# A change to a kernel

A Trainium2 kernel in Tile. Each change is traced through the code before it is run; then its result is given, and at the end why.

## The inputs

From the reference program:

~~~python
D_MODEL = 1024
BATCH = 1
SEQ = 512
DEPTH = 1
LN_EPS = 1e-5
RMS_EPS = 1e-6
GLA_HEADS = 4
GLA_DK = D_MODEL // 2
GLA_DV = D_MODEL
GLA_HK = GLA_DK // GLA_HEADS
GLA_HV = GLA_DV // GLA_HEADS
GLA_GATE_RANK = 16
GLA_TAU = 16.0
GLA_CHUNK = 64
MLA_HEADS = 8
MLA_Q_RANK = 384
MLA_KV_RANK = 256
MLA_NOPE = 128
MLA_ROPE = 64
MLA_V = 128
MLA_QK = MLA_NOPE + MLA_ROPE
ROPE_THETA = 10000.0
Q_BLOCK = 128
D_FF = 4 * D_MODEL
N_BRANCH = 2
DEEPNORM_ALPHA = (2.0 * DEPTH) ** 0.25
DEEPNORM_BETA = (8.0 * DEPTH) ** -0.25
IN_SPLITS = (GLA_DK, GLA_DK, GLA_DV, GLA_DV, GLA_GATE_RANK, MLA_Q_RANK, MLA_KV_RANK + MLA_ROPE, N_BRANCH * D_MODEL)
D_IN = sum(IN_SPLITS)
kernel_name = 'hybrid_gla_mla_deepnorm_block'
~~~

The reference program's inputs, by name, type and shape:

~~~text
x: float32 [1, 512, 1024]
positions: int32 [1, 512]
ln_in_g: float32 [1024]
ln_in_b: float32 [1024]
w_in: float32 [1, 1024, 5840]
w_gla_a2: float32 [1, 16, 512]
b_gla_a2: float32 [1, 512]
gla_norm_g: float32 [1, 1024]
w_o_gla: float32 [1, 1024, 1024]
q_a_norm_g: float32 [1, 384]
w_q_b: float32 [1, 384, 1536]
kv_a_norm_g: float32 [1, 256]
w_kv_b: float32 [1, 256, 2048]
w_o_mla: float32 [1, 1024, 1024]
b_gate: float32 [1, 2048]
w_out: float32 [1, 1024, 1024]
ln1_g: float32 [1, 1024]
ln1_b: float32 [1, 1024]
w_ff1: float32 [1, 1024, 4096]
w_ff2: float32 [1, 4096, 1024]
ln2_g: float32 [1, 1024]
ln2_b: float32 [1, 1024]
~~~

## The kernel

This version passes the check below.

~~~python
import math
from contextlib import ExitStack
import numpy as np
import concourse.bass as bass
import concourse.tile as tile
from concourse import mybir
from concourse._compat import with_exitstack
F32 = mybir.dt.float32
F32R = mybir.dt.float32r
BF = mybir.dt.bfloat16
I32 = mybir.dt.int32
U8 = mybir.dt.uint8
AF = mybir.ActivationFunctionType
ALU = mybir.AluOpType
AX = mybir.AxisListType
P = 128
T = 512
D = 1024
NT = T // P
NK = D // P
LN_EPS = 1e-5
RMS_EPS = 1e-6
GH = 4
HV = 256
MH = 8
QR = 384
KVR = 256
NOPE = 128
ROPE = 64
HQ = NOPE + ROPE
DFF = 4 * D
ALPHA = 2.0 ** 0.25
C_Q, C_K, C_V, C_R, C_A, C_G = 0, 512, 1024, 2048, 3072, 3792
LAT = 720
LQ = 16
LKV = 400
LKR = 656
MAGIC = 12582912.0
TWO_PI_1 = 6.28125
TWO_PI_2 = 0.0019350051879882812
TWO_PI_3 = 2.0 * math.pi - TWO_PI_1 - TWO_PI_2
PI_F = float(np.nextafter(np.float32(math.pi), np.float32(0.0)))
LEVELS = (1, 2, 4, 8, 16, 32, 64)
PACK_A = P + 2 * NK
PACK_B = 3 + 2 + NK + GH + 2 * NK + 2 * NK + P + 32
@with_exitstack
def tile_hybrid_block(ctx: ExitStack, tc: tile.TileContext, I, out, dbg=None):
    nc = tc.nc
    dbg = dbg or {}
    consts = ctx.enter_context(tc.tile_pool(name="consts", bufs=1))
    wp = ctx.enter_context(tc.tile_pool(name="wp", bufs=3))
    pa = ctx.enter_context(tc.tile_pool(name="pa", bufs=32))
    pb = ctx.enter_context(tc.tile_pool(name="pb", bufs=22))
    sm = ctx.enter_context(tc.tile_pool(name="sm", bufs=4))
    pm = ctx.enter_context(tc.tile_pool(name="pm", bufs=4, space=bass.MemoryType.PSUM))
    px = ctx.enter_context(tc.tile_pool(name="px", bufs=4, space=bass.MemoryType.PSUM))
    uid = [0]
    def nm(s):
        uid[0] += 1
        return f"{s}_{uid[0]}"
    def A(shape, dt=F32, n="a"):
        return pa.tile(shape, dt, tag="A", name=nm(n))
    def B(shape, dt=F32, n="b"):
        return pb.tile(shape, dt, tag="B", name=nm(n))
    def S(shape, dt=F32, n="s"):
        return sm.tile(shape, dt, tag=n, name=nm(n))
    def MM(n="mm"):
        return pm.tile([P, T], F32, tag="mm", name=nm(n))
    def PX(shape=(P, T), dt=F32, n="px"):
        return px.tile(list(shape), dt, tag="px", name=nm(n))
    def f(ap):
        return ap.bitcast(F32)
    act = nc.scalar.activation
    vtt = nc.vector.tensor_tensor
    vts = nc.vector.tensor_scalar
    stt = nc.vector.scalar_tensor_tensor
    gtt = nc.gpsimd.tensor_tensor
    mm = nc.tensor.matmul
    def bcast_row(name):
        t = A([P, D], F32, "bc")
        src = I[name]
        nc.scalar.dma_start(t, bass.AP(tensor=src.tensor, offset=src.offset, ap=[[0, P], [1, D]]))
        return t
    def split(src, hi, lo, scale=None):
        if scale is None:
            act(hi, src, AF.Copy)
            vtt(lo, src, f(hi), op=ALU.subtract)
        else:
            act(hi, src, AF.Copy, scale=scale)
            stt(lo, src, scale, f(hi), op0=ALU.mult, op1=ALU.subtract)
    ca = consts.tile([P, PACK_A], F32, name="ca")
    nc.scalar.dma_start(ca, I["c_pack_a"])
    xt = []
    def load_x(*tts):
        for tt in tts:
            t = A([P, D], F32, "x")
            for c in (slice(0, T), slice(T, D)) if tt == 0 else (slice(0, D),):
                nc.sync.dma_start(t[:, c], I["x"][tt * P:(tt + 1) * P, c])
            xt.append(t)
    load_x(0, 1)
    ident = ca[:, 0:P]
    g_in = ca[:, P:P + NK]
    b_in = ca[:, P + NK:P + 2 * NK]
    mhalf = consts.tile([P, 8], F32, name="mhalf")
    nc.vector.memset(mhalf, -0.5)
    identr = consts.tile([P, P], F32R, name="identr")
    identb = consts.tile([P, P], BF, name="identb")
    negb = consts.tile([P, P], BF, name="negb")
    stream = []
    st = {"dma": 0, "spl": 0}
    DMA_AHEAD, SPLIT_AHEAD = 2, 1
    def plan(name, c0, n, k_lo=0, k_hi=None, heads=None, res=False):
        w = I[name]
        K = w.shape[0] // P
        k_hi = K if k_hi is None else k_hi
        idx = []
        for k0 in range(k_lo, k_hi, 2):
            nk = min(2, k_hi - k0)
            if heads is None:
                src = w.rearrange("(k p) n -> p k n", p=P)
                dmas = [(slice(0, nk), src[:, k0:k0 + nk, c0:c0 + n], None)]
            else:
                hw, h0, nh = heads
                src = w.rearrange("(k p) (h c) -> p k h c", p=P, c=hw)
                cw = n // nh
                dmas = [(kk, src[:, k0 + kk, h0:h0 + nh, c0:c0 + cw], cw) for kk in range(nk)]
            idx.append(len(stream))
            stream.append({"dmas": dmas, "nk": nk, "n": n, "res": res})
        return {"idx": idx, "nk": k_hi - k_lo}
    def pump(i):
        while st["dma"] < min(len(stream), i + 1 + DMA_AHEAD):
            e = stream[st["dma"]]
            raw = wp.tile([P, 2, T], F32, tag="wraw", name=nm("wraw"))
            for sl, src, cw in e["dmas"]:
                dst = raw[:, sl, :e["n"]]
                if cw is not None:
                    dst = dst.rearrange("p (h c) -> p h c", c=cw)
                nc.sync.dma_start(dst, src)
            e["raw"] = raw
            st["dma"] += 1
        while st["spl"] < min(len(stream), i + 2 + SPLIT_AHEAD):
            e = stream[st["spl"]]
            if st["spl"] > i + SPLIT_AHEAD and not e["res"]:
                break
            nk, n = e["nk"], e["n"]
            if e["res"]:
                hi, lo = A([P, 2, T], F32R, "whr"), A([P, 2, T], F32R, "wlr")
            else:
                hi = wp.tile([P, 2, T], F32R, tag="whi", bufs=2, name=nm("whi"))
                lo = wp.tile([P, 2, T], F32R, tag="wlo", bufs=2, name=nm("wlo"))
            raw = e.pop("raw")
            st["ins"] = act(hi[:, :nk, :n], raw[:, :nk, :n], AF.Copy)
            vtt(lo[:, :nk, :n], raw[:, :nk, :n], f(hi[:, :nk, :n]), op=ALU.subtract)
            e["w"] = (hi, lo)
            st["spl"] += 1
    def weights(pl, k):
        i = pl["idx"][k // 2]
        pump(i)
        hi, lo = stream[i]["w"]
        return hi[:, k % 2, :], lo[:, k % 2, :]
    active = []
    def spawn(g):
        active.append(g)
        return g
    def step(g):
        try:
            next(g)
        except StopIteration:
            active.remove(g)
    WID = [2]
    def tick(width):
        for g in list(active[:width or WID[0]]):
            step(g)
    def finish(*gs):
        while any(g in active for g in gs):
            for g in list(active):
                if g in gs:
                    step(g)
    def gemm_fm(pl, xs, n, evac, width=None, toks=slice(0, T), accs=None):
        na = n // P
        accs = accs or [MM() for _ in range(na)]
        for k in range(pl["nk"]):
            hi, lo = weights(pl, k)
            xh, xl = xs[k][:, 0, toks], xs[k][:, 1, toks]
            first, last = k == 0, k == pl["nk"] - 1
            for a in range(na):
                c = slice(a * P, (a + 1) * P)
                o = accs[a][:, toks]
                mm(o, hi[:, c], xh, start=first, stop=False)
                mm(o, hi[:, c], xl, start=False, stop=False)
                mm(o, lo[:, c], xh, start=False, stop=last)
            if not last:
                tick(width)
        if evac is not None:
            for a in range(na):
                evac(a, accs[a])
                if a == na // 2 - 1:
                    pump(pl["idx"][-1] + 1)
        tick(width)
        return accs
    def gemm_tm(pls, xs, n, evac, width=None, tts=range(NT), guard=None):
        accs = {}
        share = n <= 256 and len(pls) == 1 and len(tts) == NT
        nk = pls[0]["nk"]
        for k in range(nk):
            ws = [weights(pl, k) for pl in pls]
            first, last = k == 0, k == nk - 1
            for tt in tts:
                c = slice(tt * P, (tt + 1) * P)
                xh, xl = xs[k][:, 0, c], xs[k][:, 1, c]
                for j, (hi, lo) in enumerate(ws):
                    if first:
                        if share and tt % 2:
                            accs[tt, j] = accs[tt - 1, j][:, 256:]
                        else:
                            accs[tt, j] = MM()
                    o = accs[tt, j][:, :n]
                    opens = first and not (share and tt % 2)
                    mm(o, xh, hi[:, :n], start=opens, stop=False, skip_group_check=share)
                    mm(o, xh, lo[:, :n], start=False, stop=False, skip_group_check=share)
                    mm(o, xl, hi[:, :n], start=False, stop=last, skip_group_check=share)
            if not last:
                tick(width)
        if guard:
            guard()
        todo = [(tt, j) for tt in tts for j in range(len(pls))]
        for i, (tt, j) in enumerate(todo):
            evac(tt, j, accs[tt, j])
            if i == len(todo) // 2 - 1:
                pump(pls[-1]["idx"][-1] + 1)
        tick(width)
    half = LAT // 2
    PL = {}
    for i in range(2):
        PL["lat", i] = plan("w_in", C_A + i * half, half, res=True)
    PL["q"] = plan("w_in", C_Q, T)
    PL["k"] = plan("w_in", C_K, T)
    for hp in range(2):
        PL["v", hp] = plan("w_in", C_V + hp * T, T)
        PL["r", hp] = plan("w_in", C_R + hp * T, T)
    def plan_qr(g):
        PL["qr", g] = plan("w_q_b", NOPE, 4 * ROPE, heads=(HQ, 4 * g, 4))
    for br in range(2):
        for mb in range(2):
            PL["g", br, mb] = plan("w_in", C_G + br * D + mb * T, T)
        plan_qr(br)
    def plan_pair(pr):
        PL["qn", pr] = plan("w_q_b", 0, 2 * P, heads=(HQ, 2 * pr, 2))
        PL["kn", pr] = plan("w_kv_b", 0, 2 * P, heads=(2 * P, 2 * pr, 2))
        PL["mv", pr] = plan("w_kv_b", P, 2 * P, heads=(2 * P, 2 * pr, 2))
    PL["yg", 0] = plan("w_o_gla", 0, T)
    plan_pair(0)
    PL["yg", 1] = plan("w_o_gla", T, T)
    plan_pair(1)
    plan_pair(2)
    plan_pair(3)
    for mb in range(2):
        PL["ym", mb] = plan("w_o_mla", mb * T, T)
    def plan_zip(key, specs):
        pls = [{"idx": [], "nk": 8} for _ in specs]
        for k0 in range(0, 8, 2):
            for j, (name, c0, kb, res) in enumerate(specs):
                pls[j]["idx"] += plan(name, c0, T, kb + k0, kb + k0 + 2, res=res)["idx"]
        PL[key] = pls
    plan_zip("out", [("w_out", 0, 0, True), ("w_out", T, 0, True)])
    FC = (12, 12, 8)
    fb = 0
    for ci, nb in enumerate(FC):
        for b in range(nb // 4):
            PL["f1", ci, b] = plan("w_ff1", (fb + 4 * b) * P, T, res=(ci == 0 and b == 0))
        if ci < 2:
            for nh in range(2):
                PL["f2", ci, nh] = plan("w_ff2", nh * T, T, fb, fb + nb)
        else:
            plan_zip("f2last", [("w_ff2", 0, fb, True), ("w_ff2", T, fb, True)])
        fb += nb
    def ln_rows(src, dst, mv, on_act=False):
        bst = S([P, 2, 6], F32, "bst")
        for j in range(2):
            nc.vector.bn_stats(bst[:, j, :], src[:, j * T:(j + 1) * T])
        nc.vector.bn_aggr(mv, bst)
        vts(mv[:, 1:2], mv[:, 1:2], LN_EPS, None, op0=ALU.add)
        gtt(mv[:, 1:2], mv[:, 1:2], mhalf[:, 0:1], op=ALU.pow)
        if on_act:
            nmr = S([P, 1], F32, "nmr")
            stt(nmr, mv[:, 0:1], -1.0, mv[:, 1:2], op0=ALU.mult, op1=ALU.mult)
            act(dst, src, AF.Identity, scale=mv[:, 1:2], bias=nmr)
        else:
            vts(dst, src, mv[:, 0:1], mv[:, 1:2], op0=ALU.subtract, op1=ALU.mult)
    def ln_transpose(rows, g, b, outs, hf, alt=False):
        tk = slice(hf * 256, (hf + 1) * 256)
        for k in range(NK):
            if len(outs) <= k:
                outs.append(A([P, 2, T], F32R, "hT"))
            p = MM() if alt and k in (4, 5) else PX()
            for i in range(2):
                nc.tensor.transpose(p[:, i * P:(i + 1) * P], rows[2 * hf + i][:, k * P:(k + 1) * P], ident)
            tmp = B([P, 256], F32, "lnt")
            act(outs[k][:, 0, tk], p[:, :256], AF.Identity, scale=g[:, k:k + 1], bias=b[:, k:k + 1])
            if alt and k % 2:
                act(tmp, p[:, :256], AF.Identity, scale=g[:, k:k + 1], bias=b[:, k:k + 1])
            else:
                vts(tmp, p[:, :256], g[:, k:k + 1], b[:, k:k + 1], op0=ALU.mult, op1=ALU.add)
            yield vtt(outs[k][:, 1, tk], tmp, f(outs[k][:, 0, tk]), op=ALU.subtract)
    mvin = consts.tile([P, NT, 2], F32, name="mvin")
    hT = []
    def ln_in0():
        for tt in range(2):
            ln_rows(xt[tt], xt[tt], mvin[:, tt, :], on_act=tt == 0)
        yield from ln_transpose(xt, g_in, b_in, hT, 0, alt=True)
    pump(-1)
    last_in = list(ln_in0())[6]
    act(identr, ident, AF.Copy)
    act(identb, ident, AF.Copy)
    cb = consts.tile([P, PACK_B], F32, name="cb")
    nc.scalar.dma_start(cb, I["c_pack_b"])
    cut = np.cumsum([0, 3, 2, NK, GH, 2 * NK, NK, NK, P, 32]).tolist()
    qag, kvg, glg, bga, bgt, ln1g, ln1b, neg, invf = [cb[:, cut[i]:cut[i + 1]] for i in range(9)]
    posi = consts.tile([P, NT], I32, name="posi")
    nc.scalar.dma_start(posi, I["positions"].rearrange("(t p) -> p t", p=P))
    lmask = consts.tile([P, len(LEVELS), 64], U8, name="lmask")
    lmi = B([P, len(LEVELS), 64], I32, "lmi")
    nc.scalar.dma_start(lmi, I["c_lmask"])
    wa2 = B([80, T], F32, "wa2")
    nc.gpsimd.memset(wa2, 0.0)
    for i in range(3):
        nc.scalar.dma_start(wa2[32 * i:32 * i + 16, :], I["w_gla_a2"])
    hbg = consts.tile([P, 2 * NK], F32, name="hbg")
    cs2 = consts.tile([P, NT, ROPE], F32, name="cs2")
    sn2 = consts.tile([P, NT, ROPE], F32, name="sn2")
    def prep():
        with tc.issue_after(last_in.ins):
            vts(hbg, bgt, 0.5, None, op0=ALU.mult)
            nc.vector.tensor_copy(negb, neg)
            nc.vector.tensor_copy(lmask, lmi)
        posf = consts.tile([P, NT], F32, name="posf")
        with tc.issue_after(last_in.ins):
            nc.vector.tensor_copy(posf, posi)
        ang = B([P, NT, 32], F32, "ang")
        for tt in range(NT):
            vts(ang[:, tt, :], invf, posf[:, tt:tt + 1], None, op0=ALU.mult)
        yield
        angs = []
        for sh in (0.0, 0.25):
            kq = B([P, NT, 32], F32, "kq")
            vts(kq, ang, 1.0 / (2.0 * math.pi), sh, op0=ALU.mult, op1=ALU.add)
            vts(kq, kq, MAGIC, None, op0=ALU.add)
            vts(kq, kq, MAGIC, None, op0=ALU.subtract)
            r = B([P, NT, 32], F32, "rr")
            stt(r, kq, -TWO_PI_1, ang, op0=ALU.mult, op1=ALU.add)
            stt(r, kq, -TWO_PI_2, r, op0=ALU.mult, op1=ALU.add)
            stt(r, kq, -TWO_PI_3, r, op0=ALU.mult, op1=ALU.add)
            vts(r, r, sh * 2.0 * math.pi, PI_F, op0=ALU.add, op1=ALU.min)
            vts(r, r, -PI_F, None, op0=ALU.max)
            angs.append(r)
            yield
        act(sn2[:, :, 32:], angs[0], AF.Sin)
        act(cs2[:, :, :32], angs[1], AF.Sin)
        nc.vector.tensor_copy(cs2[:, :, 32:], cs2[:, :, :32])
        vts(sn2[:, :, :32], sn2[:, :, 32:], -1.0, None, op0=ALU.mult)
        yield
    def rope(src, cs, sn, dst, tmp, tmp2):
        vtt(tmp, src, cs, op=ALU.mult)
        vtt(tmp2[..., 0:32], src[..., 32:64], sn[..., 0:32], op=ALU.mult)
        vtt(tmp2[..., 32:64], src[..., 0:32], sn[..., 32:64], op=ALU.mult)
        gtt(dst, tmp, tmp2, op=ALU.add)
    lat = [None] * NT
    def ev_lat(i):
        def e(a, j, ps):
            if lat[a] is None:
                lat[a] = A([P, LAT], F32, "lat")
            if (a + i) % 2 == 0:
                nc.vector.tensor_copy(lat[a][:, i * half:(i + 1) * half], ps[:, :half])
            else:
                act(lat[a][:, i * half:(i + 1) * half], ps[:, :half], AF.Copy)
        return e
    QK = [None] * GH
    def ev_q(a, ps):
        QK[a] = A([P, 2, T], F32, "qk")
        act(QK[a][:, 1, :], ps, AF.Copy, scale=P ** -0.5)
    def ev_k(a, ps):
        nc.vector.tensor_copy(QK[a][:, 0, :], ps)
    qlT, ckT, GL, KKs = [], [], [], []
    aT = B([80, T], F32R, "aT")
    wa = B([80, T], F32R, "wa")
    def rms_T(c0, n, g, outs):
        ss = S([P, NT], F32, "ss")
        for tt in range(NT):
            j = B([P, T], F32, "sqj")
            with tc.issue_after(st["ins"].ins):
                act(j[:, :n], lat[tt][:, c0:c0 + n], AF.Square, accum_out=ss[:, tt:tt + 1])
        vts(ss, ss, 1.0 / n, RMS_EPS, op0=ALU.mult, op1=ALU.add)
        rs = S([P, NT], F32, "rs")
        gtt(rs, ss, mhalf[:, :NT], op=ALU.pow)
        yield
        for tt in range(NT):
            vts(lat[tt][:, c0:c0 + n], lat[tt][:, c0:c0 + n], rs[:, tt:tt + 1], None, op0=ALU.mult)
        yield
        for k in range(n // P):
            p = PX()
            for tt in range(NT):
                nc.tensor.transpose(p[:, tt * P:(tt + 1) * P], lat[tt][:, c0 + k * P:c0 + (k + 1) * P], ident)
            yield
            o = A([P, 2, T], F32R, "latT")
            split(p, o[:, 0, :], o[:, 1, :], scale=g[:, k:k + 1])
            outs.append(o)
    t_ln = [None]
    def latents():
        p = PX()
        for tt in range(NT):
            nc.tensor.transpose(p[:16, tt * P:(tt + 1) * P], lat[tt][:, 0:16], ident)
        act(wa, wa2, AF.Copy)
        vtt(wa[64:80], wa2[64:80], f(wa[64:80]), op=ALU.subtract)
        act(aT, wa2, AF.Copy, scale=0.0)
        yield
        for i in (0, 2):
            act(aT[32 * i:32 * i + 16], p[:16, :], AF.Copy)
        at = B([16, T], F32, "at")
        vtt(at, p[:16, :], f(aT[0:16]), op=ALU.subtract)
        nc.vector.tensor_copy(aT[32:48], at)
        yield
        azs = []
        for h in range(GH):
            z = PX()
            mm(z, wa[:, h * P:(h + 1) * P], aT, start=True, stop=True)
            az = B([P, T], F32, "az")
            last = act(az, z, AF.Abs, bias=bga[:, h:h + 1])
            g = B([P, T], F32, "g")
            vts(g, z, bga[:, h:h + 1], 0.0, op0=ALU.add, op1=ALU.min)
            azs.append(az)
            GL.append(g)
            if h % 2 == 1:
                yield
        with tc.issue_after(last.ins):
            for h in range(GH):
                last = act(azs[h], azs[h], AF.Exp, scale=-1.0)
        yield
        with tc.issue_after(last.ins):
            for h in range(GH):
                last = act(azs[h], azs[h], AF.Ln, bias=1.0)
        t_ln[0] = last
        for h in range(GH):
            gtt(GL[h], GL[h], azs[h], op=ALU.subtract)
        yield
    def latents2():
        yield from rms_T(LQ, QR, qag, qlT)
        yield from rms_T(LKV, KVR, kvg, ckT)
        kr = B([P, NT, ROPE], F32, "kr")
        kt1 = B([P, NT, ROPE], F32, "kt1")
        kt2 = B([P, NT, ROPE], F32, "kt2")
        for tt in range(NT):
            rope(lat[tt][:, LKR:LKR + ROPE], cs2[:, tt, :], sn2[:, tt, :], kr[:, tt, :], kt1[:, tt, :], kt2[:, tt, :])
        yield
        krh = B([P, NT, 2, ROPE], F32R, "krh")
        krl = B([P, NT, ROPE], F32R, "krl")
        for i in range(2):
            act(krh[:, :, i, :], kr, AF.Copy)
        vtt(krl, kr, f(krh[:, :, 0, :]), op=ALU.subtract)
        yield
        KK = A([P, 2, T], F32R, "KK")
        p = PX(dt=F32R)
        for tt in range(NT):
            nc.tensor.transpose(p[:, tt * P:(tt + 1) * P], krh[:, tt].rearrange("p a b -> p (a b)"), identr)
        act(KK[:, 0, :], f(p), AF.Copy)
        p = PX(dt=F32R)
        for tt in range(NT):
            nc.tensor.transpose(p[:ROPE, tt * P:(tt + 1) * P], krl[:, tt, :], identr)
        yield
        act(KK[:ROPE, 1, :], f(p[:ROPE]), AF.Copy)
        KKs.append(KK)
    def lr(t2, s):
        v = t2[:, 0, :]
        return bass.AP(tensor=v.tensor, offset=v.offset, ap=[v.ap[0], [2 * s, T // (2 * s)], [T + s, 2], [1, s]])
    def pairs(v, s):
        return v.rearrange("p (n two s) -> p n two s", two=2, s=s)
    Vh = [None] * GH
    Rg = [None] * GH
    ogT = [None] * NK
    def proj_v(hp, guard=None):
        hs = (2 * hp, 2 * hp + 1)
        def e(a, j, ps):
            for i, h in enumerate(hs):
                if Vh[h] is None:
                    Vh[h] = (A([P, NT, HV], F32R, "vh"), A([P, NT, HV], F32R, "vl"))
                split(ps[:, i * HV:(i + 1) * HV], Vh[h][0][:, a, :], Vh[h][1][:, a, :])
        gemm_tm([PL["v", hp]], hT, T, e, guard=guard)
    def proj_r(hp):
        hs = (2 * hp, 2 * hp + 1)
        def e(a, j, ps):
            th = B([P, T], F32, "th")
            act(th, ps, AF.Tanh, scale=0.5)
            for i, h in enumerate(hs):
                if Rg[h] is None:
                    Rg[h] = A([P, NT, HV], F32, "rg")
                stt(Rg[h][:, a, :], th[:, i * HV:(i + 1) * HV], 1.0, ps[:, i * HV:(i + 1) * HV],
                    op0=ALU.add, op1=ALU.mult)
        gemm_tm([PL["r", hp]], hT, T, e)
    SS = [None] * GH
    def gla_levels(h):
        qk = QK[h]
        QK[h] = None
        rp = A([P, 2, T], F32, "rp")
        nc.vector.tensor_copy(rp[:, 1, :], GL[h])
        nc.gpsimd.memset(rp[:, 0, :], 0.0)
        SD = B([P, NT, P], F32, "SD")
        p = PX()
        for tt in range(NT):
            c = slice(tt * P, (tt + 1) * P)
            mm(p[:, c], qk[:, 0, c], qk[:, 1, c], start=True, stop=True)
        yield
        vtt(SD, p.rearrange("p (t i) -> p t i", i=P), ident[:, None, :].to_broadcast([P, NT, P]), op=ALU.mult)
        SDf = SD.rearrange("p t i -> p (t i)")
        s128 = s256 = None
        def vec(s):
            E = B([P, T], F32, "E")
            act(pairs(E, s), lr(rp, s), AF.Exp, scale=1.0 / 16.0)
            M = B([P, T], F32, "M")
            vtt(pairs(M, s), pairs(E, s), lr(qk, s), op=ALU.mult)
            if s < 256:
                Rv, Pv = pairs(rp[:, 0, :], s), pairs(rp[:, 1, :], s)
                n = T // (2 * s)
                gtt(Rv[:, :, 0, :], Rv[:, :, 0, :], Pv[:, :, 1, s - 1:s].to_broadcast([P, n, s]), op=ALU.add)
                gtt(Pv[:, :, 1, :], Pv[:, :, 1, :], Pv[:, :, 0, s - 1:s].to_broadcast([P, n, s]), op=ALU.add)
            return M
        def take(s, p):
            nonlocal s128, s256
            if s <= 64:
                n = 64 // s
                mk = lmask[:, LEVELS.index(s), :].rearrange("p (n s) -> p n s", s=s)
                nc.vector.copy_predicated(
                    SDf.rearrange("p (t n two s) -> p t n two s", t=NT, two=2, s=s)[:, :, :, 1, :],
                    mk[:, None].to_broadcast([P, NT, n, s]),
                    p[:, :256].rearrange("p (t n s) -> p t n s", t=NT, s=s))
            elif s == 128:
                s128 = B([P, 2, 2, P], F32R, "s128")
                split(p[:, :256].rearrange("p (a b) -> p a b", b=P), s128[:, 0], s128[:, 1])
            else:
                s256 = A([P, 2, 2, 2 * P], F32R, "s256")
                split(p.rearrange("p (a b) -> p a b", b=256), s256[:, 0], s256[:, 1])
        s = 1
        M = vec(1)
        yield
        prev = None
        while s < T:
            p = PX()
            if s <= 64:
                for tt in range(NT):
                    c = slice(tt * P, (tt + 1) * P)
                    mm(p[:, tt * 64:(tt + 1) * 64].rearrange("p (n s) -> p n s", s=s), M[:, c],
                       pairs(M[:, c], s)[:, :, 1, :], start=True, stop=True)
            elif s == 128:
                for i in range(2):
                    mm(p[:, i * P:(i + 1) * P], M[:, 2 * i * P:(2 * i + 1) * P],
                       M[:, (2 * i + 1) * P:(2 * i + 2) * P], start=True, stop=True)
            else:
                for j in range(2):
                    mm(p[:, j * 256:(j + 1) * 256], M[:, j * P:(j + 1) * P], M[:, 256:], start=True, stop=True)
            if prev is not None:
                take(*prev)
            prev = (s, p)
            s *= 2
            if s < T:
                M = vec(s)
            yield
        sd = A([P, 2, NT, P], F32R, "sd")
        act(sd[:, 0], SD, AF.Copy)
        gtt(sd[:, 1], SD, f(sd[:, 0]), op=ALU.subtract)
        take(*prev)
        SS[h] = (sd, s128, s256)
        yield
    def gla_out(h):
        while SS[h] is None or Vh[h] is None or Rg[h] is None:
            yield
        sd, s128, s256 = SS[h]
        def blk(j, i, w):
            if i == j:
                return sd[:, w, i, :]
            if j // 2 == i // 2:
                return s128[:, w, j // 2, :]
            return s256[:, w, j, (i - 2) * P:(i - 1) * P]
        vh, vl = Vh[h]
        ss = S([P, NT], F32, "gss")
        ps = []
        for i in range(NT):
            if i % 2 == 0:
                ps.append(PX())
            o = ps[i // 2][:, (i % 2) * HV:(i % 2 + 1) * HV]
            for j in range(i + 1):
                mm(o, blk(j, i, 0), vh[:, j, :], start=j == 0, stop=False)
                mm(o, blk(j, i, 0), vl[:, j, :], start=False, stop=False)
                mm(o, blk(j, i, 1), vh[:, j, :], start=False, stop=j == i)
            sq = B([P, HV], F32, "osq")
            act(sq, o, AF.Square, accum_out=ss[:, i:i + 1])
            if i >= 1:
                yield
        vts(ss, ss, 4.0 / HV, 4.0 * RMS_EPS, op0=ALU.mult, op1=ALU.add)
        rs = S([P, NT], F32, "grs")
        gtt(rs, ss, mhalf[:, :NT], op=ALU.pow)
        yield
        og = [B([P, 2, HV], F32, "og") for _ in range(2)]
        for i in range(NT):
            o = ps[i // 2][:, (i % 2) * HV:(i % 2 + 1) * HV]
            stt(og[i // 2][:, i % 2, :], o, rs[:, i:i + 1], Rg[h][:, i, :], op0=ALU.mult, op1=ALU.mult)
        yield
        for kk in range(2):
            k = 2 * h + kk
            p = PX()
            for tt in range(NT):
                nc.tensor.transpose(p[:, tt * P:(tt + 1) * P], og[tt // 2][:, tt % 2, kk * P:(kk + 1) * P], ident)
            yield
            o = A([P, 2, T], F32R, "ogT")
            split(p, o[:, 0, :], o[:, 1, :], scale=glg[:, k:k + 1])
            ogT[k] = o
    omT = [None] * MH
    STAG = 3
    QS = [None] * MH
    scale = HQ ** -0.5
    def mla_qr(g):
        qst = []
        def ev_qr(a, j, ps):
            src = ps[:, :4 * ROPE].rearrange("p (h c) -> p h c", c=ROPE)
            csb = cs2[:, a, None, :].to_broadcast([P, 4, ROPE])
            snb = sn2[:, a, None, :].to_broadcast([P, 4, ROPE])
            t1 = B([P, 4, ROPE], F32, "rt1")
            t2 = B([P, 4, ROPE], F32, "rt2")
            rope(src, csb, snb, t1, t1, t2)
            q2 = B([P, 4, 2, ROPE], F32R, "q2")
            split(t1, q2[:, :, 0, :], q2[:, :, 1, :], scale=scale)
            qst.append(q2)
        gemm_tm([PL["qr", g]], qlT, 4 * ROPE, ev_qr)
        def tr():
            for h in range(4):
                p = PX(dt=F32R)
                for tt in range(NT):
                    nc.tensor.transpose(p[:, tt * P:(tt + 1) * P], qst[tt][:, h].rearrange("p a b -> p (a b)"), identr)
                yield
                q = B([P, T], F32R, "QS")
                act(q, f(p), AF.Copy)
                QS[4 * g + h] = q
        return spawn(tr())
    def mla_pair(pr):
        vt = [None] * NT
        qn = [None] * 2
        kn = [None] * 2
        def ev_v(a, j, ps):
            t = B([P, 2, 256], F32R, "mv")
            split(ps[:, :256], t[:, 0, :], t[:, 1, :])
            vt[a] = t
        def ev_n(dst, sc):
            def e(a, ps):
                dst[a] = A([P, 2, T], F32R, "qn")
                split(ps, dst[a][:, 0, :], dst[a][:, 1, :], scale=sc)
            return e
        gemm_fm(PL["qn", pr], qlT, 256, ev_n(qn, scale))
        gemm_fm(PL["kn", pr], ckT, 256, ev_n(kn, None))
        return ([spawn(mla_head(2 * pr + a, a, qn[a], kn[a], vt)) for a in range(2)],
                lambda guard=None: gemm_tm([PL["mv", pr]], ckT, 256, ev_v, guard=guard))
    def mla_head(h, hl, qn, kn, vt):
        for _ in range(STAG * hl):
            yield
        KK, qs = KKs[0], QS[h]
        Ps = []
        P02 = B([P, T], F32, "P02")
        for i in range(NT):
            n = P * (i + 1)
            nn = max(n, 2 * P)
            c = slice(i * P, (i + 1) * P)
            p = PX()
            o = p[:, :nn]
            mm(o, qn[:, 0, c], kn[:, 0, :nn], start=True, stop=False)
            mm(o, qn[:, 0, c], kn[:, 1, :nn], start=False, stop=False)
            mm(o, qn[:, 1, c], kn[:, 0, :nn], start=False, stop=False)
            mm(o, qs[:, c], KK[:, 0, :nn], start=False, stop=False)
            mm(o, qs[:ROPE, c], KK[:ROPE, 1, :nn], start=False, stop=False)
            mm(p[:, c], identb, negb, start=False, stop=True)
            mx = S([P, 1], F32, "mx")
            nc.vector.tensor_reduce(mx, p[:, :n], axis=AX.X, op=ALU.max, negate=True)
            Pm = P02[:, :P] if i == 0 else P02[:, P:] if i == 2 else B([P, T], F32, "Pm")
            sme = S([P, 1], F32, "sme")
            act(Pm[:, :n], p[:, :n], AF.Exp, bias=mx, accum_out=sme)
            nc.vector.reciprocal(sme, sme)
            vts(Pm[:, :n], Pm[:, :n], sme, None, op0=ALU.mult)
            Ps.append(Pm)
            if i != 0:
                yield
        PT = [A([P, 2, T], F32R, "PT0"), A([P, 2, T], F32R, "PT1"), B([P, 2, 256], F32R, "PT2")]
        plan_t = ([(i, 0, i) for i in range(4)], [(i - 1, 1, i) for i in range(1, 4)] + [(3, 3, 3)],
                  [(i - 2, 2, i) for i in range(2, 4)])
        for b, (pl, pt) in enumerate(zip(plan_t, PT)):
            n = len(pl) * P
            p = PX()
            for cc, j, i in pl:
                nc.tensor.transpose(p[:, cc * P:(cc + 1) * P], Ps[i][:, j * P:(j + 1) * P], ident)
            split(p[:, :n], pt[:, 0, :], pt[:, 1, :])
            if b != 1:
                yield
        PT0, PT1, PT2 = PT
        while vt[NT - 1] is None:
            yield
        o = PX()
        for j in range(NT):
            c = slice(hl * P, (hl + 1) * P)
            vh, vl = vt[j][:, 0, c], vt[j][:, 1, c]
            if j == 0:
                ph, pl, od = PT0[:, 0, :], PT0[:, 1, :], o
            elif j == 1:
                ph, pl, od = PT1[:, 0, :384], PT1[:, 1, :384], o[:, 128:]
            elif j == 2:
                ph, pl, od = PT2[:, 0, :], PT2[:, 1, :], o[:, 256:]
            else:
                ph, pl, od = PT1[:, 0, 384:], PT1[:, 1, 384:], o[:, 384:]
            mm(od, vh, ph, start=j == 0, stop=False)
            mm(od, vh, pl, start=False, stop=False)
            mm(od, vl, ph, start=False, stop=j == NT - 1)
        yield
        om = A([P, 2, T], F32R, "omT")
        split(o, om[:, 0, :], om[:, 1, :])
        omT[h] = om
    def ln_in1():
        for i in range(4):
            if i == 0:
                load_x(2)
            if i == 2:
                load_x(3)
            yield
        with tc.issue_after(last_in.ins):
            for tt in (2, 3):
                ln_rows(xt[tt], xt[tt], mvin[:, tt, :])
        yield
        yield from ln_transpose(xt, g_in, b_in, hT, 1, alt=False)
    t_ln1 = spawn(ln_in1())
    t_prep = None
    for hf in range(2):
        if hf == 1:
            finish(t_ln1)
            t_prep = spawn(prep())
        for i in range(2):
            gemm_tm([PL["lat", i]], hT, half, ev_lat(i), tts=(2 * hf, 2 * hf + 1))
    t_lat = spawn(latents())
    gemm_fm(PL["q"], hT, T, ev_q)
    t_lat2 = spawn(latents2())
    gemm_fm(PL["k"], hT, T, ev_k)
    finish(t_prep, t_lat)
    lv = [False] * GH
    def lane_levels():
        for h in range(GH):
            yield from gla_levels(h)
            lv[h] = True
    def lane_out():
        for h in range(GH):
            yield from gla_out(h)
    t_lv, t_out = spawn(lane_levels()), spawn(lane_out())
    def levels_upto(h):
        while not lv[h]:
            step(t_lv)
    WID[0] = 3
    proj_v(0)
    proj_r(0)
    finish(t_lat2)
    proj_v(1, lambda: levels_upto(1))
    proj_r(1)
    t_gla = [t_lv, t_out]
    gt = [None] * NK
    for br in range(2):
        for mb in range(2):
            def ev_g(a, ps):
                m = mb * 4 + a
                if gt[m] is None:
                    gt[m] = A([P, 2, T], F32, "gt")
                act(gt[m][:, br, :], ps, AF.Tanh, scale=0.5, bias=hbg[:, br * NK + m:br * NK + m + 1])
            gemm_fm(PL["g", br, mb], hT, T, ev_g)
        mla_qr(br)
    hT = None
    def y_gla(mb):
        def ev_y(a, ps):
            g = gt[mb * 4 + a]
            stt(g[:, 0, :], g[:, 0, :], 1.0, ps, op0=ALU.add, op1=ALU.mult)
        gemm_fm(PL["yg", mb], ogT, T, ev_y)
    mT = []
    def y_mla(mb):
        def ev_y2(a, ps):
            g = gt[mb * 4 + a]
            stt(g[:, 1, :], g[:, 1, :], 1.0, ps, op0=ALU.add, op1=ALU.mult)
            vtt(g[:, 0, :], g[:, 0, :], g[:, 1, :], op=ALU.add)
            m = A([P, 2, T], F32R, "mT")
            split(g[:, 0, :], m[:, 0, :], m[:, 1, :], scale=0.5)
            mT.append(m)
        gemm_fm(PL["ym", mb], omT_lazy, T, ev_y2)
    class Lazy:
        def __getitem__(self, h):
            while omT[h] is None:
                tick(2)
            return omT[h]
    omT_lazy = Lazy()
    finish(*t_gla)
    WID[0] = 2
    y_gla(0)
    WID[0] = 4
    t0, mv = mla_pair(0)
    mv()
    y_gla(1)
    t1, mv = mla_pair(1)
    mv(lambda: finish(*t0))
    t2, mv = mla_pair(2)
    mv(lambda: finish(*t1))
    t3, mv = mla_pair(3)
    mv(lambda: finish(*t2))
    y_mla(0)
    res = []
    def residual():
        bg, bb = bcast_row("ln_in_g"), bcast_row("ln_in_b")
        for tt in range(NT):
            t = A([P, D], F32, "res")
            nc.sync.dma_start(t, I["x"][tt * P:(tt + 1) * P, :])
            res.append(t)
        yield
        vts(bg, bg, ALPHA, None, op0=ALU.mult)
        vts(bb, bb, ALPHA, None, op0=ALU.mult)
        for tt in range(NT):
            t = res[tt]
            vts(t, t, mvin[:, tt, 0:1], mvin[:, tt, 1:2], op0=ALU.subtract, op1=ALU.mult)
            gtt(t, t, bg, op=ALU.mult)
            gtt(t, t, bb, op=ALU.add)
            yield
    t_res = spawn(residual())
    y_mla(1)
    finish(t_res)
    def ev_res(a, j, ps):
        vtt(res[a][:, j * T:(j + 1) * T], ps, res[a][:, j * T:(j + 1) * T], op=ALU.add)
    h1T = []
    def ln1(hf):
        for tt in (2 * hf, 2 * hf + 1):
            mv = S([P, 2], F32, "mv")
            ln_rows(res[tt], res[tt], mv)
            yield
        for k, _ in enumerate(ln_transpose(res, ln1g, ln1b, h1T, hf)):
            if k % 2:
                yield
    gemm_tm(PL["out"], mT, T, ev_res, tts=(0, 1))
    t_ln = spawn(ln1(0))
    gemm_tm(PL["out"], mT, T, ev_res, tts=(2, 3))
    finish(t_ln)
    t_ln = spawn(ln1(1))
    accs = gemm_fm(PL["f1", 0, 0], h1T, T, None, toks=slice(0, 256))
    finish(t_ln)
    def residual1():
        bg, bb = bcast_row("ln1_g"), bcast_row("ln1_b")
        yield
        vts(bg, bg, ALPHA, None, op0=ALU.mult)
        vts(bb, bb, ALPHA, None, op0=ALU.mult)
        for tt in range(NT):
            gtt(res[tt], res[tt], bg, op=ALU.mult)
            gtt(res[tt], res[tt], bb, op=ALU.add)
            yield
    def ln2(tt, bst=None):
        mv = S([P, 2], F32, "mv")
        r = res[tt]
        if bst is None:
            bst = S([P, 2, 6], F32, "bst")
            for j in range(2):
                nc.vector.bn_stats(bst[:, j, :], r[:, j * T:(j + 1) * T])
        nc.vector.bn_aggr(mv, bst)
        vts(mv[:, 1:2], mv[:, 1:2], LN_EPS, None, op0=ALU.add)
        gtt(mv[:, 1:2], mv[:, 1:2], mhalf[:, 0:1], op=ALU.pow)
        for j in range(2):
            c = slice(j * T, (j + 1) * T)
            stt(r[:, c], r[:, c], mv[:, 0:1], bg[:, c], op0=ALU.subtract, op1=ALU.mult)
            stt(r[:, c], r[:, c], mv[:, 1:2], bb[:, c], op0=ALU.mult, op1=ALU.add)
            nc.sync.dma_start(out[tt * P:(tt + 1) * P, c], r[:, c])
        yield
    for ci, nb in enumerate(FC):
        hid = []
        def ev_h(a, ps):
            hh = A([P, 2, T], F32R, "hid")
            r = B([P, T], F32, "relu")
            act(r, ps, AF.Relu)
            act(hh[:, 0, :], r, AF.Square)
            gtt(r, r, r, op=ALU.mult)
            vtt(hh[:, 1, :], r, f(hh[:, 0, :]), op=ALU.subtract)
            hid.append(hh)
        for b in range(nb // 4):
            if ci == 0 and b == 0:
                gemm_fm(PL["f1", ci, b], h1T, T, ev_h, toks=slice(256, T), accs=accs)
                spawn(residual1())
            else:
                gemm_fm(PL["f1", ci, b], h1T, T, ev_h)
        if ci < 2:
            for nh in range(2):
                gemm_tm([PL["f2", ci, nh]], hid, T, lambda a, j, ps: ev_res(a, nh, ps))
        else:
            bg, bb = bcast_row("ln2_g"), bcast_row("ln2_b")
            gemm_tm(PL["f2last"], hid, T, ev_res, tts=(0, 1))
            spawn(ln2(0))
            spawn(ln2(1))
            gemm_tm(PL["f2last"], hid, T, ev_res, tts=(2,))
            spawn(ln2(2))
            tt, r, bst = 3, res[3], S([P, 4, 6], F32, "bst4")
            for c0, n in ((0, T), (T, 256), (T + 256, 256)):
                acc = MM()[:, :n]
                ws = slice(c0 % T, c0 % T + n)
                for k in range(nb):
                    hi, lo = weights(PL["f2last"][c0 // T], k)
                    xh, xl = hid[k][:, 0, tt * P:], hid[k][:, 1, tt * P:]
                    mm(acc, xh, hi[:, ws], start=k == 0, stop=False)
                    mm(acc, xh, lo[:, ws], start=False, stop=False)
                    mm(acc, xl, hi[:, ws], start=False, stop=k == nb - 1)
                    tick(None)
                vtt(r[:, c0:c0 + n], acc, r[:, c0:c0 + n], op=ALU.add)
                for j in range(c0 // 256, (c0 + n) // 256):
                    nc.vector.bn_stats(bst[:, j, :], r[:, j * 256:(j + 1) * 256])
            finish(spawn(ln2(3, bst)))
_FLAT = {
    'x': (T, D), 'positions': (T,), 'ln_in_g': (D,), 'ln_in_b': (D,), 'w_in': (D, 5840), 'w_gla_a2': (16, 512),
    'w_o_gla': (D, D), 'w_q_b': (QR, MH * HQ), 'w_kv_b': (KVR, MH * 256), 'w_o_mla': (D, D), 'w_out': (D, D),
    'ln1_g': (D,), 'ln1_b': (D,), 'w_ff1': (D, DFF), 'w_ff2': (DFF, D), 'ln2_g': (D,), 'ln2_b': (D,),
}
def _host(inputs):
    arrays = {n: np.ascontiguousarray(np.asarray(inputs[n]).reshape(s)) for n, s in _FLAT.items()}
    def cols(name):
        return np.asarray(inputs[name]).reshape(-1, P).T
    e = np.arange(0, ROPE, 2, dtype=np.float32) / np.float32(ROPE)
    invf = (np.float32(1.0) / np.power(np.float32(10000.0), e)).astype(np.float32)
    i = np.arange(P)
    neg = np.where(i[:, None] >= i[None, :], 0.0, -1e30).astype(np.float32)
    lm = np.zeros((P, len(LEVELS), 64), np.int32)
    for li, s in enumerate(LEVELS):
        right = i.reshape(-1, 2, s)[:, 1, :].reshape(-1)
        lm[:, li] = (i[:, None] // (2 * s) == right[None, :] // (2 * s)) & ((i[:, None] // s) % 2 == 0)
    arrays['c_lmask'] = lm
    arrays['c_pack_a'] = np.ascontiguousarray(np.concatenate(
        [np.eye(P, dtype=np.float32), cols('ln_in_g'), cols('ln_in_b')], axis=1))
    arrays['c_pack_b'] = np.ascontiguousarray(np.concatenate(
        [cols(n) for n in ('q_a_norm_g', 'kv_a_norm_g', 'gla_norm_g', 'b_gla_a2', 'b_gate', 'ln1_g', 'ln1_b')]
        + [neg, np.broadcast_to(invf, (P, 32))], axis=1))
    return arrays
def kernel(**inputs):
    import concourse.bacc as _bacc
    import concourse.tile as _tile
    from concourse.bass_utils import run_bass_kernel_spmd as _run
    nc = _bacc.Bacc("TRN2", target_bir_lowering=False, num_devices=1)
    arrays, aps = {}, {}
    for name, a in _host(inputs).items():
        arrays[f"in_{name}_dram"] = a
        aps[name] = nc.dram_tensor(f"in_{name}_dram", a.shape, mybir.dt.from_np(a.dtype), kind="ExternalInput").ap()
    o = nc.dram_tensor("out_0_dram", (T, D), F32, kind="ExternalOutput").ap()
    with _tile.TileContext(nc, schedule_with_timeline_sim=True) as tc:
        tile_hybrid_block(tc, aps, o)
    r = _run(nc, [arrays], core_ids=[0])
    return r.results[0]["out_0_dram"].reshape(1, T, D)
~~~

## The check

Each version is built for the chip and then run in the instruction-level simulator with its race detector on. The run must end, and the outputs must be finite and agree with the reference within bounds. A version can fail by a data race, a semaphore race, a deadlock, NaN or inf, wrong values, a read of memory that it has not written, or a refusal by the build. The simulator fills memory that was never written with NaN and refuses most reads of bytes that still belong to an earlier tile. Tile gives a tile its slot at its first write; tiles of one tag take their slots in the order in which the code first writes them, while other ready work may be reordered; a deadlock over slots is found when the kernel is built.

## Change 1, to the kernel above

~~~diff
--- before.py
+++ after.py
@@ -58,8 +58,9 @@
     def nm(s):
         uid[0] += 1
         return f"{s}_{uid[0]}"
+    TAG_C = ('PT0', 'PT1', 'res')
     def A(shape, dt=F32, n="a"):
-        return pa.tile(shape, dt, tag="A", name=nm(n))
+        return pa.tile(shape, dt, tag="C" if n in TAG_C else "A", bufs=4 if n in TAG_C else 28, name=nm(n))
     def B(shape, dt=F32, n="b"):
         return pb.tile(shape, dt, tag="B", name=nm(n))
     def S(shape, dt=F32, n="s"):
@@ -287,11 +288,11 @@
             act(dst, src, AF.Identity, scale=mv[:, 1:2], bias=nmr)
         else:
             vts(dst, src, mv[:, 0:1], mv[:, 1:2], op0=ALU.subtract, op1=ALU.mult)
-    def ln_transpose(rows, g, b, outs, hf, alt=False):
+    def ln_transpose(rows, g, b, outs, hf, alt=False, n="h0"):
         tk = slice(hf * 256, (hf + 1) * 256)
         for k in range(NK):
             if len(outs) <= k:
-                outs.append(A([P, 2, T], F32R, "hT"))
+                outs.append(A([P, 2, T], F32R, n))
             p = MM() if alt and k in (4, 5) else PX()
             for i in range(2):
                 nc.tensor.transpose(p[:, i * P:(i + 1) * P], rows[2 * hf + i][:, k * P:(k + 1) * P], ident)
@@ -833,7 +834,7 @@
             mv = S([P, 2], F32, "mv")
             ln_rows(res[tt], res[tt], mv)
             yield
-        for k, _ in enumerate(ln_transpose(res, ln1g, ln1b, h1T, hf)):
+        for k, _ in enumerate(ln_transpose(res, ln1g, ln1b, h1T, hf, n="h1")):
             if k % 2:
                 yield
     gemm_tm(PL["out"], mT, T, ev_res, tts=(0, 1))
@@ -871,7 +872,7 @@
     for ci, nb in enumerate(FC):
         hid = []
         def ev_h(a, ps):
-            hh = A([P, 2, T], F32R, "hid")
+            hh = A([P, 2, T], F32R, "hid0" if len(hid) < 8 else "hid1")
             r = B([P, T], F32, "relu")
             act(r, ps, AF.Relu)
             act(hh[:, 0, :], r, AF.Square)
~~~

### Trace

1. Hunks in order.
 - `TAG_C` and `A`: names `PT0`, `PT1`, `res` go to tag "C" with `bufs=4`; every other `A(...)` tile stays in tag "A", whose `bufs` falls from the pool's 32 to 28.
 - `ln_transpose`: gains `n="h0"`, replacing the literal "hT".
 - `ln1`: passes `n="h1"`.
 - `ev_h`: names "hid0"/"hid1".

2. Do the renames move tiles? `TAG_C` holds neither "h0", "h1", "hid0" nor "hid1", so all land in tag "A". The default `n="h0"` serves both `ln_in0` and `ln_in1`. These change names only.

3. Space: each A slot is 4096 bytes (`[P, 2, T]` F32; `s256` `[P,2,2,256]` likewise). 28 + 4 equals the earlier 32 slots, so the total is unchanged. `res` `[P, D]` F32 also fits a C slot.

4. Does tag A ever need more than 28? Early phase: `PL["lat", i]` is `res=True`, 8 entries of hi+lo = 16. With 8 hT, `xt[2]`, `xt[3]` and `lat[0]`, `lat[1]` that makes 28. `finish(t_ln1)` ends the x tiles before `lat[2]`, `lat[3]`. It fits exactly.

5. Now the GLA lanes, counted in steps. `gla_levels` has 12 yields: two before the loop, nine in it (s = 1..256), one at the end. A `gemm` of 8 k-tiles gives 8 ticks. `t_lv` steps: proj_v(0) 1-8, proj_r(0) 9-16, proj_v(1) 17-23, guard 24-25, last tick 26, proj_r(1) 27-34, gate (0,0) 35-42, gate (0,1) 43-50. Head 3 owns steps 37-48, so its `sd` and `s256` are written at step 48, in tick 6 of gate (0,1).

6. `gla_out` takes 8 steps a head. Head 0 starts in proj_r(0)'s last tick and writes ogT1 in proj_v(1)'s tick 7. Head 1 starts in proj_v(1)'s last tick and writes ogT3 in proj_r(1)'s tick 7. Head 2 waits for `SS[2]` at step 36 (gate (0,0), tick 2), writes ogT4 in that gemm's last tick and ogT5 in tick 1 of gate (0,1).

7. A mid trip: at proj_v(1)'s evacuation live A tiles are hT 8, QK 2, qlT+ckT 5, KK 1, sd1+s256 2, rp2 1, Vh1 2, Vh2/Vh3 4, Rg1 1, ogT 2 = 28. It fits with nothing spare. `lat` is already gone: its last reader is the rope of `latents2`, in proj_v(0) tick 2.

8. Gate (0,1), tick 1: hT 8, QK3 1, qlT/ckT/KK 6, rp3 1, Vh3 2, Rg3 1, ogT0-5 6, gt0-3 4 = 29. Is that a deadlock already? ogT5's first write waits, but level steps 43-46 need only B and px tiles (ogT5's p, `prev` and one new: 3 of 4 px slots). `vec(256)` at step 46 then ends rp3 and QK3. Other ready work may overtake, so this one resolves, leaving 27.

9. Step 48: `sd = A(...)` takes slot 28. Then `take(*prev)` runs `s256 = A(...)`, the 29th. Which of the 28 can be released before `s256` is written?
 - sd3 and Vh3: `gla_out(3)` at i=2 reads `s256[:, w, j, ...]`, so their last reads wait for s256.
 - Rg3: `stt(og..., rs[:, i:i + 1], Rg[h]...)` needs `ss` from all four i, so it waits too.
 - hT: the gates (1,0) and (1,1) still read it. They need PSUM tiles from `pm`, `bufs=4`, all four held by gate (0,1) until `ev_g` writes gt4-7. Those are tag A tiles first written later in the code than s256, so they queue behind it.
 - qlT, ckT, KK, gt0-3, ogT0-5: their next readers (`mla_qr`, `mla_pair`, `mla_head`, `y_gla`) come after gemms that need the same `pm` slots.
 None can go first. Every wait returns to s256.

10. Does the same place close with 32 slots? s256 takes the 29th, gt4-6 fill 32, and i=3 of `gla_out(3)` can then run and release Vh3, sd3 and s256 for gt7. Hence the four slots moved to C were in use here, long before any `PT0` or `res` exists.

11. Tag C, briefly: two heads of a pair need exactly 4 slots, and `mla_head` of the next pair queues behind the readers of the previous one. Full ordering there is not followed further, since step 9 comes earlier.

12. Weighing: the slot cycle at head 3's `s256` does not depend on timing, as it follows from first-write order and live tiles. No race or wrong operand was found ahead of it. Forecast: the build's slot allocation finds a deadlock in tag A during gate (0,1).

Verdict before the run: it deadlocks (chance of passing: 5 in 100).

### Result

The version deadlocked.

~~~text
DeadlockException: Deadlock detected!
Tile s256_469_2452 (needed by I-2453, InstActivation from kernel.py::87) is waiting for a slot of tag 'A' of pool 'pa' (bufs=28); all of that tag's slots are held by KK_194_1060, gt_431_2273, gt_432_2275, gt_436_2283, gt_437_2285, h0_12_117, h0_15_125, h0_18_133, h0_21_141, h0_24_149, h0_27_157, h0_30_165, h0_33_173, latT_150_830, latT_155_856, latT_157_876, latT_175_956, latT_180_985, ogT_307_1643, ogT_314_1675, ogT_368_1952, ogT_376_1990, ogT_441_2299, ogT_450_2335, rg_379_2009, sd_468_2449, vh_322_1709, vl_323_1710.
Tile mm_487_2540 (needed by I-2541, InstMatmult from kernel.py::220) is waiting for a slot of tag 'mm' of pool 'pm' (bufs=4); all of that tag's slots are held by mm_443_2307, mm_444_2308, mm_445_2309, mm_446_2310.
Tile whi_493_2577 (needed by I-2579, InstActivation from kernel.py::153) is waiting for a slot of tag 'whi' of pool 'wp' (bufs=2); all of that tag's slots are held by whi_475_2472, whi_482_2518.
Tile wraw_521_2691 (needed by I-2692, InstDMACopy from kernel.py::139) is waiting for a slot of tag 'wraw' of pool 'wp' (bufs=3); all of that tag's slots are held by wraw_481_2516, wraw_492_2575, wraw_501_2611.
If the tiles on a line above must be live at the same time, raise bufs= for their tag or give some of them another tag.
  line 947, in kernel: with _tile.TileContext(nc, schedule_with_timeline_sim=True) as tc:
~~~

## Trying a fix

Step 9 found this: the message's `s256_469` waits on tag 'A' (bufs=28), held by eight `h0` tiles, `sd_468`, `vh_322`, `vl_323` and the rest. A repair can lend C's idle four slots to tiles dead before `PT0`; four `h0` tiles need no new lifetime.

~~~diff
--- before.py
+++ after.py
@@ -59,5 +59,5 @@
         uid[0] += 1
         return f"{s}_{uid[0]}"
-    TAG_C = ('PT0', 'PT1', 'res')
+    TAG_C = ('PT0', 'PT1', 'res', 'h0c')
     def A(shape, dt=F32, n="a"):
         return pa.tile(shape, dt, tag="C" if n in TAG_C else "A", bufs=4 if n in TAG_C else 28, name=nm(n))
@@ -293,5 +293,5 @@
         for k in range(NK):
             if len(outs) <= k:
-                outs.append(A([P, 2, T], F32R, n))
+                outs.append(A([P, 2, T], F32R, n if k < 4 else n + "c"))
             p = MM() if alt and k in (4, 5) else PX()
             for i in range(2):
~~~

Until gate (1,1) ends, A loses four slots and four residents, so its other tiles keep the 24 slots they had beside eight hT tiles. `h1c` stays in A. New risk lies between hT and `res`: A peaks near 26 by count, while two heads need four C slots and `guard` finishes each pair before the next writes `PT0`. Once `res` fills C, A again has what 32 slots left. Space is unchanged, so a pass is likely. Chance of passing: 90 in 100.

The patched version passed the check.

The run confirms that the two changed lines together end the build's deadlock and that `PT0`, `PT1` and `res` can follow the `h0c` tiles in tag "C"; neither line makes a difference alone. The patched version was not run on a chip. The patch cures the fault for the check. It gives up C's exclusive use by the three names of the change. `sd` and `s256`, also dead before `PT0`, are another place, untried.

## Why change 1 failed

The deciding rule, stated with the check, is that a tile takes its slot at its first write, in code order per tag. A tile that no holder can make room for without that tile's own write can therefore never be placed. Before the change, tag "A" had 32 slots: `s256` took the 29th, three further gt tiles filled the rest, and head 3's output could then release slots for the last one. Nothing but those spare slots protected these lines.

On a chip. The build stops while the instructions are being ordered, so no program exists and nothing reaches a chip.

The trace in hindsight. The forecast was right, and steps 9 and 10 hold: step 9 decided the case by asking which holders could go before s256, and its list matches the message tile for tile. The result settles step 8's doubt: ogT_450 holds a slot, so that shortage resolved. Step 11 left tag "C" unfollowed. The failing build stopped before it could matter; the pass of the patched version shows that the order there works, with four `h0c` tiles ahead of the first `PT0`.

To carry over. When slots move from a shared tag to a new tag, count the live tiles left in the old tag at its peak, including times before the new tag's tiles exist. At each tile that does not fit, check whether any holder can be released without that tile being written.
